# A change to a kernel

A Trainium2 kernel in raw Bass. Each change is traced through the code before it is run; then its result is given, and at the end why.

## The inputs

From the reference program:

~~~python
D_MODEL = 1024
BATCH = 1
SEQ = 1024
DEPTH = 1
GDN_HEADS = 8
GDN_DK = 128
GDN_DV = 128
CONV_K = 4
CHUNK = 64
DSA_HEADS = 8
DSA_DH = 128
KV_RANK = 256
IDX_HEADS = 8
IDX_DIM = 64
TOPK_MAX = 256
Q_BLOCK = 128
NUM_BUCKETS = 32
MAX_DISTANCE = 128
EPS = 1e-6
GDN_W = GDN_HEADS * GDN_DV
DSA_W = DSA_HEADS * DSA_DH
SPLITS = (GDN_HEADS * GDN_DK, GDN_HEADS * GDN_DK, GDN_W,
          GDN_W, GDN_HEADS, GDN_HEADS,
          DSA_W, KV_RANK, DSA_W,
          IDX_HEADS * IDX_DIM, IDX_DIM, IDX_HEADS,
          2 * D_MODEL)
PROJ_W = sum(SPLITS)
kernel_name = 'hybrid_gdn_dsa_gated_merge_block'
_drawn_inputs = setup_inputs
def setup_inputs(seed: int = 0) -> dict:
    key = jax.random.key(seed)
    ks = jax.random.split(key, 20)
    nrm = jax.random.normal
    D = D_MODEL
    x = nrm(ks[0], (BATCH, SEQ, D), jnp.float32)
    c = nrm(ks[1], (BATCH, D), jnp.float32)
    norm_g = 1.0 + 0.02 * nrm(ks[2], (DEPTH, D), jnp.float32)
    w_ada = nrm(ks[3], (DEPTH, D, 3 * D), jnp.float32) * D ** -0.5
    b_ada = 0.01 * nrm(ks[4], (DEPTH, 3 * D), jnp.float32)
    w_in = nrm(ks[5], (DEPTH, D, PROJ_W), jnp.float32) * D ** -0.5
    conv_w = nrm(ks[6], (DEPTH, CONV_K, 2 * GDN_HEADS * GDN_DK + GDN_W), jnp.float32) * CONV_K ** -0.5
    a_log = jnp.log(jax.random.uniform(ks[7], (DEPTH, GDN_HEADS), jnp.float32, 1.0, 16.0))
    dt = jnp.exp(jax.random.uniform(ks[8], (DEPTH, GDN_HEADS), jnp.float32,
                                    math.log(1e-3), math.log(1e-1)))
    dt_bias = jnp.log(jnp.expm1(dt))
    gdn_norm_g = 1.0 + 0.02 * nrm(ks[9], (DEPTH, GDN_DV), jnp.float32)
    w_o_gdn = nrm(ks[10], (DEPTH, GDN_W, D), jnp.float32) * GDN_W ** -0.5
    kv_norm_g = 1.0 + 0.02 * nrm(ks[11], (DEPTH, KV_RANK), jnp.float32)
    w_uk = nrm(ks[12], (DEPTH, KV_RANK, DSA_HEADS, DSA_DH), jnp.float32) * KV_RANK ** -0.5
    w_uv = nrm(ks[13], (DEPTH, KV_RANK, DSA_HEADS, DSA_DH), jnp.float32) * KV_RANK ** -0.5
    w_o_dsa = nrm(ks[14], (DEPTH, DSA_W, D), jnp.float32) * DSA_W ** -0.5
    w_out = nrm(ks[15], (DEPTH, D, D), jnp.float32) * D ** -0.5
    rel_bias = 0.5 * nrm(ks[16], (NUM_BUCKETS, DSA_HEADS), jnp.float32)
    final_g = 1.0 + 0.02 * nrm(ks[17], (D,), jnp.float32)
    return {'x': x, 'c': c, 'norm_g': norm_g, 'w_ada': w_ada, 'b_ada': b_ada, 'w_in': w_in,
            'conv_w': conv_w, 'a_log': a_log, 'dt_bias': dt_bias, 'gdn_norm_g': gdn_norm_g,
            'w_o_gdn': w_o_gdn, 'kv_norm_g': kv_norm_g, 'w_uk': w_uk, 'w_uv': w_uv,
            'w_o_dsa': w_o_dsa, 'w_out': w_out, 'rel_bias': rel_bias, 'final_g': final_g}
def setup_inputs(seed=0):
    import zlib
    import numpy as np
    out = dict(_drawn_inputs(seed))
    spreads = {}
    factors = {'norm_g': 5.61,
     'b_ada': 6.559,
     'gdn_norm_g': 28.98,
     'kv_norm_g': 8.0,
     'rel_bias': 3.61,
     'final_g': 7.96}
    for name, (base, spread) in spreads.items():
        noise = np.random.default_rng([zlib.crc32(name.encode()), seed]).standard_normal(out[name].shape)
        drawn = base * np.exp(spread * noise) if base else spread * noise
        out[name] = __import__('jax').numpy.asarray(drawn.astype(out[name].dtype))
    for name, factor in factors.items():
        out[name] = (out[name] * factor).astype(out[name].dtype)
    return out
~~~

## The kernel

This version passes the check below. Parts that the changes do not touch are left out, as marked.

~~~python
import concourse.bass as bass
from concourse import mybir
from contextlib import ExitStack
import itertools
import numpy as np
F32 = mybir.dt.float32
F16 = mybir.dt.float16
BF16 = mybir.dt.bfloat16
ALU = mybir.AluOpType
ACT = mybir.ActivationFunctionType
AX = mybir.AxisListType
P = 128
T = 1024
D = 1024
NT = T // P
KD = D // P
H = 8
# ... lines 18 to 24 left out
SHRINK = 1.0 / 16
# ... lines 26 to 65 left out
def phase_front(nc, g):
    with ExitStack() as ctx:
        sb = lambda n, s, d=F32: ctx.enter_context(nc.sbuf_tensor("a_" + n, s, d))
        sem = lambda n: nc.alloc_semaphore("a_" + n)
        win = g.w_in[0].rearrange("(k p) n -> p k n", p=P)
        bank = lambda k: g.ps[:, k * BANK:(k + 1) * BANK]
# ... lines 72 to 83 left out
        quarter = lambda half, keys: h32[:, half, 4 * keys:4 * keys + 4]
# ... lines 85 to 126 left out
        place_of = lambda i: (0, GROUPS[0].index(i)) if i in GROUPS[0] else (1, GROUPS[1].index(i))
# ... lines 128 to 141 left out
        proj, kept, first_sum, second_sum, third_sum, gated, stored = (
            sem("proj"), sem("kept"), sem("first_sum"), sem("second_sum"), sem("third_sum"), sem("gated"), g.stored)
# ... lines 144 to 169 left out
        def _(sp):
# ... lines 171 to 220 left out
            for u in range(UNITS):
# ... lines 222 to 239 left out
                if u == UNITS - 1:
                    sp.wait_ge(masked, len(RANKED))
                    sp.dma_start(g.mask_dram, mask).then_inc(mask_out, 16)
# ... lines 243 to 252 left out
        def _(pool):
# ... lines 254 to 258 left out
            for n, block_of in ((2, quarter(0, 0)), (3, quarter(0, 1))):
# ... lines 260 to 316 left out
        def _(pe):
# ... lines 318 to 422 left out
            def index(k):
                if k == 0:
                    pe.wait_ge(ql_ok, 6)
                    pe.wait_ge(twin_low, 32)
                elif k == 1:
                    pe.wait_ge(ql_ok, 8)
                    pe.wait_ge(kl_ok, 2)
                elif k == 2:
                    pe.wait_ge(kl_ok, 2)
                    pe.wait_ge(small_t_ok, 2)
                elif k == 3:
                    pe.wait_ge(small_ok, 2)
                    pe.wait_ge(rows_ok, 1)
                elif k == 5:
                    pe.wait_ge(twin_high, 32)
                if k >= 4:
                    pe.wait_ge(acc, done_by[k - 4])
                def products(i, e):
                    rows, tok = slice(64 * (e % 2), 64 * (e % 2) + 64), slice(i * P, (i + 1) * P)
                    for c0, c1 in ((c0, min((i + 1) * P, c0 + BANK)) for c0 in range(0, (i + 1) * P, BANK)):
                        at = k % 4 * T + c0 + BANK * (i == 2)
                        for step, (a, b) in enumerate(((q_hi, k_hi), (q_hi, k_lo), (q_lo, k_hi))):
                            last = nc.tensor.matmul(g.ps[:, at:at + c1 - c0], a[rows, e // 2, tok], b[rows, c0:c1], start=step == 0, stop=step == 2)
                            if step == 2 and (i >= 6 or c1 == (i + 1) * P):
                                last.then_inc(dots, 1)
                            yield
                for _ in itertools.zip_longest(*(products(i, e) for i, e in items[k])):
                    pass
# ... lines 451 to 454 left out
            index(0)
            for k in range(1, len(items)):
                index(k)
# ... lines 458 to 462 left out
            def product(u, x, of, b, first):
                w_h, w_l, (o_h, o_l) = op_hi[u % 2][:, x], op_lo[u % 2][:, x], of
                if u < 4:
                    for j in range(4):
                        tok, out = slice(j * P, (j + 1) * P), g.ps[:, b * BANK + j * P:b * BANK + (j + 1) * P]
                        for k in range(4):
                            nc.tensor.matmul(out, o_h[:, k, tok], w_h[:, k], start=first and j == 0 and k == 0, stop=False, skip_group_check=True)
                            nc.tensor.matmul(out, o_h[:, k, tok], w_l[:, k], start=False, stop=False, skip_group_check=True)
                            last = nc.tensor.matmul(out, o_l[:, k, tok], w_h[:, k], start=False, stop=k == 3, skip_group_check=True)
                else:
                    for k in range(4):
                        nc.tensor.matmul(bank(b), w_h[:, k], o_h[:, k], start=first and k == 0, stop=False, skip_group_check=True)
                        nc.tensor.matmul(bank(b), w_h[:, k], o_l[:, k], start=False, stop=False, skip_group_check=True)
                        last = nc.tensor.matmul(bank(b), w_l[:, k], o_h[:, k], start=False, stop=k == 3, skip_group_check=True)
                last.then_inc(proj, 1)
# ... lines 478 to 503 left out
            for u in range(UNITS):
# ... lines 505 to 519 left out
                product(u, A11, B11, x, True)
# ... lines 521 to 523 left out
                product(u, A12, B21, y, True)
# ... lines 525 to 529 left out
                product(u, S2, T2, x, False)
# ... lines 531 to 535 left out
                product(u, S1, T1, z, True)
                aside(u, 3)
                pe.wait_ge(kept, 4 * u + 2)
                product(u, S3, T3, x, False)
                aside(u, 4)
                pe.wait_ge(kept, 4 * u + 3)
                product(u, S4, B22, z, False)
                aside(u, 5)
                pe.wait_ge(kept, 4 * u + 4)
                product(u, A22, T4, x, False)
# ... lines 546 to 551 left out
        def _(act):
# ... lines 553 to 610 left out
            def high_t(n):
                act.wait_ge(t_ok, n + 1)
                nc.scalar.copy(t_hi[n], (quarter(1, 1), quarter(1, 0), quarter(0, 0), quarter(0, 1))[n]).then_inc(t_cast, 1)
# ... lines 614 to 654 left out
            def keep(u, count, to, bank_of, free=None):
                act.wait_ge(proj, 7 * u + count)
# ... lines 657 to 680 left out
            for u in range(UNITS):
# ... lines 682 to 694 left out
                if 2 <= v < UNITS:
                    act.wait_ge(w_in[v % 2], 16 * (v // 2 + 1))
                    act.wait_ge(proj, 7 * u)
# ... lines 698 to 714 left out
                act.wait_ge(proj, 7 * u + 4)
# ... lines 716 to 736 left out
                act.wait_ge(proj, 7 * u + 7)
# ... lines 738 to 744 left out
        def _(dve):
# ... lines 746 to 851 left out
            b11, b12, b21, b22 = quarter(0, 0), quarter(1, 0), quarter(0, 1), quarter(1, 1)
# ... lines 853 to 991 left out
            def middle(u):
                dve.wait_ge(proj, 7 * u + 2)
                dve.wait_ge(kept, 4 * u + 1)
                nc.vector.tensor_tensor(slot_of(u, C11), bank(3 * (u % 2) + 1), slot_of(u, C11), ALU.add).then_inc(first_sum, 1)
            def ending(u):
                dve.wait_ge(proj, 7 * u + 6)
# ... lines 998 to 1067 left out
def phase_delta(nc, g, block):
    with ExitStack() as ctx:
        sb = lambda n, s, d=F32: ctx.enter_context(nc.sbuf_tensor("e_" + n, s, d))
        sem = lambda n: nc.alloc_semaphore("e_" + n)
# ... lines 1072 to 1098 left out
        s_pos, s_neg = sb("s_pos", [P, NT, H]), sb("s_neg", [P, NT, H])
        unseen = g.const[:, K_AFTER:K_AFTER + P]
        state, r_sb, n_sb = (g.shared[:, 7 * T + 256 * n:7 * T + 256 * (n + 1)].rearrange("p (c t) -> p c t", c=2) for n in (1, 2, 3))
        w_in = g.piece_in
        diag_out, diag_pool, lb_in = sem("diag_out"), sem("diag_pool"), [sem(f"lb_in{n}") for n in range(4)]
        qh_ok, ql_ok, q_out = sem("qh_ok"), sem("ql_ok"), [sem("q_out0"), sem("q_out1")]
        (w_cast, w_ready, proj, raw_ok, pad, conv, silu, consts, row_in, span_ok, gam_ok, kt, sqk, kd_ok, kk, s_ok, at_ok, sub, base_ok, b2_ok, turned, flip_ok,
         sk_ok, vt, vs_ok, qt, sqq, qk, attn_ok, xm, x16_ok, tx, up, x_ok, t_ok) = (
            sem(n) for n in "w_cast w_ready proj raw_ok pad conv silu consts row_in span_ok gam_ok kt sqk kd_ok kk s_ok at_ok sub base_ok b2_ok turned flip_ok "
            "sk_ok vt vs_ok qt sqq qk attn_ok xm x16_ok tx up x_ok t_ok".split())
        (z_in, gn_in, mean, rms, rms_inv, gated, out_turned, ah_ok, al_ok, ck_ok, norm_mm, norm_rt, norm_ok, ct_ok, cth_ok, lift_in, lift_h, lift_l,
         mask_in, ct_l, bg_in, acc, gate_mm, gate_row, gate_out, q_back, m_ok) = (
            sem(n) for n in "z_in gn_in mean rms rms_inv gated out_turned ah_ok al_ok ck_ok norm_mm norm_rt norm_ok ct_ok cth_ok lift_in lift_h lift_l "
            "mask_in ct_l bg_in acc gate_mm gate_row gate_out q_back m_ok".split())
        wg_in = [sem(f"wg_in{k}") for k in range(KD)]
        ga_in, m_out = [sem(f"ga_in{n}") for n in range(4)], [sem(f"m_out{n}") for n in range(4)]
        g.near_bias, g.ck_read, g.near_ok = norm_rt, ck_ok, lift_h
        g.m_ok, g.m_out, g.q_back, g.gate_row, g.mask_read, g.lift_l, g.ct_split, g.ga_in, g.wg_in = m_ok, m_out, q_back, gate_row, mask_in, lift_l, ct_l, ga_in, wg_in
        ks, r_ok, tr, n_ok, qs_ok, kdv, st_ok, o_ok, oss = ([sem(n + "0"), sem(n + "1")] for n in "ks r_ok tr n_ok qs_ok kdv st_ok o_ok oss".split())
        bank = lambda k: g.ps[:, k * BANK:(k + 1) * BANK]
        tiles = lambda k: bank(k).rearrange("p (i n) -> p i n", n=P)
        short = lambda k: bank(k).rearrange("p (i n) -> p i n", n=64)
        at = lambda k, i: g.ps[:, k * BANK + i * P:k * BANK + (i + 1) * P]
        half_at = lambda k, i: g.ps[:, k * BANK + i * 64:k * BANK + (i + 1) * 64]
        edge = lambda half, part, i: g.ps[:, (2 + half) * BANK + part * 256 + i * 32:(2 + half) * BANK + part * 256 + (i + 1) * 32]
        edges = lambda half, part, rows: g.ps[rows, (2 + half) * BANK + part * 256:(2 + half) * BANK + (part + 1) * 256].rearrange("p (i n) -> p i n", n=32)
        quadrant = lambda half: slice(64 * half, 64 * half + 64)
        even, odd = (lambda half, e=e: slice(64 * half + 32 * e, 64 * half + 32 * e + 32) for e in range(2))
        win = g.w_in[0].rearrange("(k p) n -> p k n", p=P)
        wo = g.w_o_gdn[0].rearrange("(k p) n -> p k n", p=P)
        ones = g.const[:, K_ONES:K_ONES + P]
        ident = g.const[:, K_ID:K_ID + P]
        ORDER = (1, 2, 0)
        QUERY, LATENT, OUT = 3 * H, 4 * H, 4 * H + 2
        PIECES = OUT + KD
        END = 8 * PIECES + 4
        a = g.o[:].bitcast(F16).rearrange("p h (n t) -> p h n t", n=2)
        o_tile = lambda h, i: g.o[:, h, i * P:(i + 1) * P]
        ck = raw[:, :, PAD:PAD + T]
        squares = g.yq[:, 0:2 * T].rearrange("p (n t) -> p n t", t=T)
        norm = prep[:, 2]
# ... lines 1140 to 1145 stand in the diff
            e = u - FIRST - 2 * (h % 2)
            return e // 2 if e >= 0 and e % 2 == 0 and e // 2 < 3 * NT else None
        def before(h, each):
            return h // 2 * each
        def staged(n):
            return raw[:, n % 2, PAD:PAD + BANK].bitcast(F16).rearrange("p (two t) -> p two t", two=2)
        def blocks(t, w, second):
            return t.rearrange("p i (c two w) -> p i c two w", two=2, w=w)[:, :, :, second]
        def columns(t, w, second):
            return t.rearrange("p (c two w) -> p c two w", two=2, w=w)[:, :, second]
        @block.sync
        def _(sp):
            def load(m):
                sp.wait_ge(w_ready, m - 2)
                h, nn = divmod(m, 3)
                if m >= OUT:
                    src = wo[:, :, (m - OUT) * P:(m - OUT + 1) * P]
                else:
                    c0 = (C_Q, C_K, C_V)[ORDER[nn]] + h * P if h < H else C_QB + (m - QUERY) * P if m < LATENT else C_CKV + (m - LATENT) * P
                    src = win[:, :, c0:c0 + P]
                sp.dma_start(w32[:], src).then_inc(w_in, 16)
            def diagonal(h):
                sp.wait_ge(at_ok, NT * (h + 1))
                if h:
                    sp.wait_ge(base_ok, h)
                for b in range(NT if h else NT // 2):
                    rows = slice(b * BASE, (b + 1) * BASE)
                    sp.dma_start(g.diag_dram[b], a_t[h % 2][rows, :, rows]).then_inc(diag_out, 16)
                sp.wait_ge(diag_out, 16 * (NT * h + NT // 2))
                if h == 0:
                    sp.wait_ge(diag_pool, 16 * NT // 2)
                sp.wait_ge(gam_ok, 2 * h + 2)
                if h:
                    sp.wait_ge(xm, 3 * h - 2)
                each = BASE * NT * BASE // 4
                for n in range(4):
                    sp.dma_start(lb[:, n * each:(n + 1) * each],
                                 bass.AP(g.diag_dram.tensor, n * each, [[4 * each, NT], [0, BASE], [1, each]])).then_inc(lb_in[n], 16)
            def row_load(h):
                if h:
                    sp.wait_ge(base_ok, h)
                sp.dma_start(lb[:, T:2 * T], bass.AP(g.by_head_dram.tensor, h * T, [[0, P], [1, T]])).then_inc(row_in, 16)
            def gate_load(h):
                if h:
                    sp.wait_ge(out_turned, 16 * h)
                sp.dma_start(zb[:], g.z_dram[:, h * P:(h + 1) * P].rearrange("(i p) d -> p i d", p=P)).then_inc(z_in, 16)
            def turn_out(h):
                sp.wait_ge(al_ok, h + 1)
                sp.dma_start_transpose(a[:, h].rearrange("p n (i t) -> p (n i) t", t=P), out_parts).then_inc(out_turned, 16)
            def product(n):
                return g.m_dram[n // 2 * P:(n // 2 + 1) * P, n % 2 * BANK:(n % 2 + 1) * BANK]
            row_load(0)
            sp.dma_start(gn[:], g.gdn_norm_g[0].rearrange("(p o) -> p o", o=1)).then_inc(gn_in, 16)
            for q in range(2):
                sp.dma_start(kvg[:, q:q + 1], g.kv_norm_g[0, q * P:(q + 1) * P].rearrange("(p o) -> p o", o=1)).then_inc(gn_in, 16)
            for slot in range(END):
                if slot == 75:
                    for n in range(8):
                        sp.wait_ge(g.stored[n], 16 * 8)
                if slot % SLOTS == 11 and 0 <= (slot - 83) // SLOTS < H:
                    gate_load((slot - 83) // SLOTS)
                if slot % 8 == 6 and slot // 8 + 3 < PIECES:
                    load(slot // 8 + 3)
                if slot % SLOTS == 6 and 0 <= (slot - 102) // SLOTS < H:
                    turn_out((slot - 102) // SLOTS)
                if slot % SLOTS == 15 and slot < SLOTS * H:
                    diagonal(slot // SLOTS)
                if slot % SLOTS == 23 and slot // SLOTS + 1 < H:
                    row_load(slot // SLOTS + 1)
                if slot % 4 == 3 and 2 * QUERY <= slot // 4 < 2 * LATENT:
                    n = slot // 4 - 2 * QUERY
                    sp.wait_ge(ql_ok, n + 1)
                    sp.dma_start(g.q_dram[:, :, n // 2, n % 2 * BANK:(n % 2 + 1) * BANK], staged(n)).then_inc(q_out[n % 2], 16)
                if slot == 212:
                    sp.wait_ge(attn_ok, 2 * H)
                    sp.wait_ge(xm, 3 * H)
                    sp.dma_start(lift, g.w_uk[0].rearrange("(q p) h d -> p q (h d)", p=P)).then_inc(lift_in, 16)
# ... lines 1223 to 1237 stand in the diff
                    sp.wait_ge(lift_l, 2)
                    sp.dma_start(lift.rearrange("p n (h t) -> p (n h) t", t=NEAR),
                                 bass.AP(g.rows_dram.tensor, 0, [[1, P], [K_BUCKETS, H], [1, NEAR]])).then_inc(lift_in, 16)
                if slot in (304, 310, 316, 322):
                    n, part = divmod((slot - 304) // 6, 2)
                    four = slice(4 * part, 4 * part + 4)
                    sp.wait_ge(acc, 1 + KD)
                    sp.dma_start((g.q_hi, g.q_lo)[n][:, four], g.q_dram[:, n, four]).then_inc(q_back, 16)
                if slot % 4 == 0 and 0 <= (slot - 260) // 4 < 16:
                    n = (slot - 260) // 4
                    if n < 4:
                        sp.wait_ge(base_ok, H)
# ... lines 1250 to 1260 stand in the diff
            sp.wait_ge(mask_in, 16)
            sp.wait_ge(q_back, 64)
            for e in range(4):
                sp.wait_ge(m_out[e], 16 * 4)
        @block.gpsimd
        def _(pool):
            def substitute(h):
                EACH = 2 * (BASE - 1) + 1
                table = lb[:].rearrange("p (j t i) -> p j t i", t=NT, i=BASE)
                pool.wait_ge(b2_ok, h)
                nc.gpsimd.tensor_copy(tc, g.const[:, K_UNIT:K_UNIT + BASE].unsqueeze(1).broadcast_to([P, NT, BASE])).then_inc(sub, 1)
                for j in range(BASE - 1):
                    left = BASE - 1 - j
                    part = tmp[:, 0:NT * left].rearrange("p (t i) -> p t i", i=left)
                    if j % 4 == 0:
                        pool.wait_ge(lb_in[j // 4], 16 * (h + 1))
                    pool.wait_ge(sub, EACH * h + 2 * j + 1)
                    nc.gpsimd.tensor_tensor(part, table[:, j, :, j + 1:BASE], tc[:, :, j:j + 1].broadcast_to([P, NT, left]), ALU.mult).then_inc(sub, 1)
                    pool.wait_ge(sub, EACH * h + 2 * j + 2)
                    last = nc.gpsimd.tensor_tensor(tc[:, :, j + 1:BASE], tc[:, :, j + 1:BASE], part, ALU.subtract)
                    last.then_inc(sub, 1)
                pool.wait_ge(sub, EACH * (h + 1))
                pool.nop().then_inc(base_ok, 1)
            def spans(h):
                shape = [P, NT, P]
                pool.wait_ge(row_in, 16 * (h + 1))
                nc.gpsimd.tensor_tensor(span, span, g.csum[:, :, h:h + 1].broadcast_to(shape), ALU.subtract).then_inc(span_ok, 1)
                if h == 0:
                    pool.wait_ge(consts, 1)
                pool.wait_ge(span_ok, 2 * h + 1)
                nc.gpsimd.tensor_tensor(span, span, unseen.unsqueeze(1).broadcast_to(shape), ALU.add).then_inc(span_ok, 1)
            spans(0)
            def split_lift(hi, lo, n):
                pool.wait_ge(lift_in, 16 * n)
                nc.gpsimd.tensor_copy(hi, lift).then_inc(lift_h, 1)
                pool.wait_ge(lift_h, n)
                nc.gpsimd.tensor_tensor(lo, lift, hi, ALU.subtract).then_inc(lift_l, 1)
            for slot in range(END):
                if slot == 15:
                    pool.wait_ge(at_ok, NT)
# ... lines 1301 to 1315 left out
        def _(act):
            def evict(h, j):
# ... lines 1318 to 1320 left out
                act.wait_ge(proj, 6 * h + j + 1)
# ... lines 1322 to 1376 left out
            def query(n):
                act.wait_ge(proj, 6 * H + n + 1)
# ... lines 1379 to 1383 left out
            def latent(n):
                b, half = divmod(n, 2)
                cols = slice(half * BANK, (half + 1) * BANK)
                act.wait_ge(proj, 2 * LATENT + n + 1)
# ... lines 1388 to 1399 left out
            def output_high(h, half):
                act.wait_ge(gated, NT * h + 4 * half + 4)
                cols = slice(half * BANK, (half + 1) * BANK)
                nc.scalar.mul(out_parts[:, cols], g.o[:, h, cols], SHRINK).then_inc(ah_ok, 1)
            def cast(m):
                act.wait_ge(w_in, 16 * (m - 1))
                if m >= 3:
                    act.wait_ge(proj, 2 * (m - 2))
                if m == OUT:
                    act.wait_ge(gn_in, 48)
                if m >= OUT:
# ... lines 1411 to 1416 left out
            for slot in range(END):
# ... lines 1418 to 1452 left out
                if slot % 8 == 4 and 3 <= slot // 8 + 2 < PIECES:
# ... lines 1454 to 1456 left out
                if slot % 4 == 3 and 2 * LATENT <= slot // 4 < 2 * OUT:
# ... lines 1458 to 1479 left out
        def _(dve):
# ... lines 1481 to 1485 left out
            def rest(m):
                dve.wait_ge(w_cast, m - 1)
                if m >= OUT:
# ... lines 1489 to 1594 left out
            for slot in range(END):
# ... lines 1596 to 1674 left out
                        lengths(h, 1)
                    if u == 13:
                        scales(h)
                    if u in (44, 45):
                        keys(h, u - 44)
                    if u in (8, 9, 10):
                        convolve(h, 0, u - 8)
                    if u in (15, 16, 17, 23, 24, 25):
                        convolve(h, (u - 7) // 8, (u - 7) % 8)
                if slot % 8 == 5 and 3 <= slot // 8 + 2 < PIECES:
                    rest(slot // 8 + 2)
                for h in heads(slot):
                    if slot - SLOTS * h == 101:
                        dve.wait_ge(ah_ok, 2 * h + 2)
                        nc.vector.scalar_tensor_tensor(out=out_parts[:, T:2 * T], in0=g.o[:, h], scalar=SHRINK, in1=out_parts[:, 0:T],
                                                       op0=ALU.mult, op1=ALU.subtract).then_inc(al_ok, 1)
                if slot % 4 == 3 and 2 * QUERY <= slot // 4 < 2 * LATENT:
                    n = slot // 4 - 2 * QUERY
                    dve.wait_ge(qh_ok, n + 1)
                    nc.vector.scalar_tensor_tensor(out=staged(n)[:, 1], in0=bank(n % 2), scalar=P ** -0.5, in1=staged(n)[:, 0],
                                                   op0=ALU.mult, op1=ALU.subtract).then_inc(ql_ok, 1)
                if slot in (289, 290):
                    n = slot - 289
                    dve.wait_ge(norm_ok, 4)
                    dve.wait_ge(gn_in, 48)
                    dve.wait_ge(ck_ok, 8)
                    nc.vector.scalar_tensor_tensor(out=ck[:, n], in0=ck[:, n], scalar=kvg[:, n:n + 1], in1=norm,
                                                   op0=ALU.mult, op1=ALU.mult).then_inc(ct_ok, 1)
                if slot in (291, 292):
                    n = slot - 291
                    dve.wait_ge(cth_ok, n + 1)
                    nc.vector.tensor_tensor(g.ct_lo[:, n], ck[:, n], g.ct_hi[:, n], ALU.subtract).then_inc(ct_l, 1)
                if slot in range(272, 304, 4):
                    k = (slot - 272) // 4
                    if k == 0:
                        dve.wait_ge(bg_in, 16)
                    dve.wait_ge(wg_in[k], 16)
                    dve.wait_ge(acc, 1 + k)
                    nc.vector.scalar_tensor_tensor(out=g.acc, in0=w_gate[k], scalar=g.sc_col[:, k:k + 1], in1=g.acc,
                                                   op0=ALU.mult, op1=ALU.add).then_inc(acc, 1)
# ... lines 1715 to 1727 stand in the diff
                    nc.vector.reciprocal(norm[:, cols], norm[:, cols]).then_inc(norm_ok, 1)
        @block.tensor
        def _(pe):
            mm = nc.tensor.matmul
            def project(slot):
# ... lines 1733 to 1738 stand in the diff
                        pe.wait_ge(w_ready, m - 1)
                    if 2 <= n < 2 * QUERY + 2:
                        pe.wait_ge(raw_ok, 2 * (n - 1))
                    elif 2 <= n < 2 * LATENT + 2:
                        pe.wait_ge(ql_ok, n - 2 * QUERY - 1)
                    elif 2 <= n < 2 * OUT + 2:
                        pe.wait_ge(ck_ok, 2 * (n - 2 * LATENT - 1))
                    elif n >= 2:
                        pe.wait_ge(m_ok, n - 2 * OUT - 1)
                cols = slice(half * BANK, (half + 1) * BANK)
                if m == OUT and half == 0:
                    pe.wait_ge(out_turned, 16 * (2 * quarter + 2))
                if n == 0:
                    if quarter == 3:
                        pe.nop().then_inc(proj, 1)
                    return
                for k in (2 * quarter, 2 * quarter + 1):
                    x_hi, x_lo = (a[:, k, 0, cols], a[:, k, 1, cols]) if m >= OUT else (g.h_hi[:, k, cols], g.h_lo[:, k, cols])
                    last = three(nc.tensor, bank(half), w_hi[:, m % 3, k], w_lo[:, m % 3, k], x_hi, x_lo, k == 0, k == KD - 1)
                if quarter == 3:
                    last.then_inc(proj, 1)
            def products(h, half):
                pe.wait_ge(silu, 3 * h + 1)
                if h:
                    pe.wait_ge(attn_ok, 2 * (h - 1) + half + 1)
                for t in range(4):
                    tok = slice((4 * half + t) * P, (4 * half + t + 1) * P)
                    last = mm(at(4 + half, t), ky[:, h % 4, tok], ky[:, h % 4, tok], start=True, stop=True)
                last.then_inc(kk, 1)
            def turn_v(h, half):
                pe.wait_ge(silu, 3 * h + 2)
                if h + 1 < H:
                    pe.wait_ge(at_ok, NT * (h + 1) + 4 * half + 4)
                else:
                    pe.wait_ge(attn_ok, 2 * h + half + 1)
                for t in range(4):
                    i = 4 * half + t
                    last = nc.tensor.transpose(at(4 + half, t), vy[h % 2][:, i * P:(i + 1) * P], ident)
                last.then_inc(vt, 1)
            def turn_k(h, half):
# ... lines 1779 to 1885 left out
                            products(h, half)
                    if u == 44:
                        outer64(h)
                    if u == 42:
                        middle64(h)
                    if u == 40:
                        outer32(h)
                    if u == 38:
                        middle32(h)
                    if u == 36:
                        outer16(h)
                    if u == 34:
                        middle16(h)
                if slot == 274:
                    pe.wait_ge(ck_ok, 8)
                    pe.wait_ge(t_ok, H)
                    for half in range(HALVES):
                        for b in range(2):
                            last = mm(bank(2 + half), ones, squares[:, b, half * BANK:(half + 1) * BANK], start=(b == 0), stop=(b == 1))
                    last.then_inc(norm_mm, 1)
                if slot == 310:
                    pe.wait_ge(lift_l, 3)
                    pe.wait_ge(kdv[0], 4 * NT)
                    pe.wait_ge(kdv[1], 4 * NT)
                    for h in range(H):
                        to = g.ps[:, 4 * BANK + h * NEAR:4 * BANK + (h + 1) * NEAR]
                        mm(to, g.flip_h[:], g.bias_hi[:, h], start=True, stop=False)
                        last = mm(to, g.flip_h[:], g.bias_lo[:, h], start=False, stop=True)
                    last.then_inc(norm_mm, 1)
                if slot == 318:
                    pe.wait_ge(acc, 1 + KD)
                    pe.wait_ge(norm_rt, 1)
                    for half in range(HALVES):
                        last = mm(bank(2 + half)[0:1], ones[:, 0:1], g.acc[:, half * BANK:(half + 1) * BANK], start=True, stop=True)
                    last.then_inc(gate_mm, 1)
PROJECT_BANK = (5, 7, 0, 1, 2, 3, 4, 6)
def project_rows(nc, g, s, b, half, k):
    n = 4 * s + 2 * b + half
    cols = slice(half * BANK, (half + 1) * BANK)
    at = PROJECT_BANK[n] * BANK
# ... lines 1926 to 1939 stand in the diff
                    last.then_inc(proj, 1)
def phase_merge(nc, g, block):
    with ExitStack() as ctx:
        sb = lambda n, s, d=F32: ctx.enter_context(nc.sbuf_tensor("i_" + n, s, d))
        sem = lambda n: nc.alloc_semaphore("i_" + n)
        w32, w_hi, w_lo = g.w32, g.w_hi, g.w_lo
        flat = g.o[:].rearrange("p h t -> p (h t)")
        v_hi = flat[:, 0:4 * T].bitcast(F16).rearrange("p (k n) -> p k n", n=D)
        v_lo = flat[:, 4 * T:8 * T].bitcast(BF16).rearrange("p (k n) -> p k n", n=D)
        b_hi, b_lo = g.q_hi, g.q_lo
        m_hi, m_lo = g.h_hi, g.h_lo
        gb, m1 = (g.arena[:, 2 * n * T:2 * (n + 1) * T].rearrange("p (s t) -> p s t", t=BANK) for n in range(2))
        x, y = (g.arena[:, (4 + 2 * n) * T:(6 + 2 * n) * T].rearrange("p (s t) -> p s t", t=D) for n in range(2))
        fg, gate = g.arena[:, 8 * T:9 * T], g.arena[:, 9 * T:10 * T]
        ss, tail = sb("ss", [P, 4]), sb("tail", [P, 4])
        w_in, w_cast, w_ready = g.w_in_dsa, sem("w_cast"), g.w_ready
        fg_in, proj, free = sem("fg_in"), sem("proj"), sem("free")
        gb_in, m_in, GB_BEFORE, M_BEFORE = g.ga_in, g.wg_in, 64, 16
        split_ok = sem("split_ok")
        summed, hi_ok, lo_ok = sem("summed"), sem("hi_ok"), sem("lo_ok")
        out_mm, gate_ok, res, sq_ok, mean, root, inv, done = (sem(n) for n in "out_mm gate_ok res sq_ok mean root inv done".split())
        x_in, y_out = [sem("x_in0"), sem("x_in1")], [sem("y_out0"), sem("y_out1")]
        bank = lambda k: g.ps[:, k * BANK:(k + 1) * BANK]
        wo, wv = g.w_o_dsa[0].rearrange("(k p) n -> p k n", p=P), g.w_out[0].rearrange("(k p) n -> p k n", p=P)
        PARTS = ((0, BANK), (BANK, BANK + BANK // 2), (BANK + BANK // 2, D))
        order = [("v", 0), ("v", 1), ("o", 2), ("v", 2), ("o", 3), ("v", 3)]
        def attention_left(engine):
            engine.wait_ge(g.b_l, NT * H // 2)
            engine.wait_ge(g.pv, NT * H // 2)
        @block.sync
        def _(sp):
            attention_left(sp)
            def load(j):
                which, u = order[j]
                sp.dma_start(w32[:, j % 2], (wo if which == "o" else wv)[:, :, u * UNIT:(u + 1) * UNIT]).then_inc(w_in[j % 2], 16)
            load(0)
            load(1)
            for i in range(2):
                sp.dma_start(x[:, i], g.x[0, i * P:(i + 1) * P, :]).then_inc(x_in[i], 16)
            sp.dma_start(fg, g.final_g.partition_broadcast(P)).then_inc(fg_in, 16)
# ... lines 1980 to 2005 left out
        def _(pool):
            attention_left(pool)
            for j, (which, u) in enumerate(order):
                pool.wait_ge(w_in[j % 2], 16 * (j // 2 + 2))
                if which == "o":
                    pool.wait_ge(proj, 4 * (u - 1))
# ... lines 2012 to 2021 left out
        def _(pe):
            project_blocks(nc, pe, g, w_ready, proj, free)
# ... lines 2024 to 2041 left out
        def _(act):
            attention_left(act)
            with act.Fori(0, 2) as t:
                for n in range(8):
                    b, half = divmod(n, 2)
                    act.wait_ge(summed, t * 8 + n + 1)
                    nc.scalar.mul(m_hi[:, bass.ds(t * 4 + b, 1), half * BANK:(half + 1) * BANK], m1[:, n % 4].unsqueeze(1), SHRINK).then_inc(hi_ok, 1)
# ... lines 2049 to 2066 left out
        def _(dve):
            dve.nop().then_inc(free, 8)
            attention_left(dve)
            with dve.Fori(0, 2) as t:
                for n in range(8):
                    b, half = divmod(n, 2)
                    dve.wait_ge(proj, t * 8 + n + 1)
# ... lines 2074 to 2080 left out
                    nc.vector.scalar_tensor_tensor(out=m_lo[at], in0=m1[:, n % 4].unsqueeze(1), scalar=SHRINK,
# ... lines 2082 to 2084 left out
            for i in range(NT - 1):
# ... lines 2086 to 2089 left out
                nc.vector.scalar_tensor_tensor(out=y[:, e], in0=g.ps[:, e * T:(e + 1) * T], scalar=1.0 / SHRINK, in1=gate,
# ... lines 2091 to 2104 left out
            for part, (c0, c1) in enumerate(PARTS):
                cols = slice(c0, c1)
                dve.wait_ge(out_mm, 2 * NT - 1 + part)
                nc.vector.scalar_tensor_tensor(out=y[:, 1, cols], in0=g.ps[:, at[part]:at[part] + c1 - c0], scalar=1.0 / SHRINK, in1=gate[:, cols],
# ... lines 2109 to 2126 left out
def phase_attention(nc, g, block):
    ct_hi, ct_lo, uk_hi, uk_lo, uv_hi, uv_lo, bias = g.ct_hi, g.ct_lo, g.uk_hi, g.uk_lo, g.uv_hi, g.uv_lo, g.bias
    mask, added = g.mask_in, g.added
    q_hi, q_lo = g.q_hi, g.q_lo
    with ExitStack() as ctx:
        sb = lambda n, s, d=F32: ctx.enter_context(nc.sbuf_tensor("l_" + n, s, d))
        sem = lambda n: nc.alloc_semaphore("l_" + n)
# ... lines 2134 to 2148 left out
        (kv, kv_h, kv_l, cut_ok, less_ok, logit, top_ok, exp_ok, inv, high_ok, low_ok, pv, got, b_h, b_l) = (
            sem(n) for n in "kv kv_h kv_l cut_ok less_ok logit top_ok exp_ok inv high_ok low_ok pv got b_h b_l".split())
# ... lines 2151 to 2154 left out
        g.b_l, g.pv, g.w_in_dsa, g.w_ready = b_l, pv, w_in, sem("w_ready")
# ... lines 2156 to 2160 left out
        bank = lambda k: g.ps[:, k * BANK:(k + 1) * BANK]
# ... lines 2162 to 2172 left out
        def delta_left(engine, written):
            engine.wait_ge(g.m_ok, 2 * KD)
            engine.wait_ge(g.gate_row, 1)
            if written:
                for e in range(4):
                    engine.wait_ge(g.m_out[e], 16 * 4)
# ... lines 2179 to 2199 left out
        def _(pe):
            def piece(m):
# ... lines 2202 to 2206 left out
                if m == 0:
                    pe.wait_ge(g.lift_l, 2)
                    pe.wait_ge(g.ct_split, 2)
                    pe.wait_ge(g.m_ok, 2 * KD - 1)
                elif m == 1:
                    pe.wait_ge(g.m_ok, 2 * KD)
# ... lines 2213 to 2225 left out
                        for q in range(2):
                            nc.tensor.matmul(out, ct_hi[:, q, tok], uv_hi[:, q, head], start=i == 0 and q == 0, stop=False, skip_group_check=True)
                            nc.tensor.matmul(out, ct_hi[:, q, tok], uv_lo[:, q, head], start=False, stop=False, skip_group_check=True)
                            last = nc.tensor.matmul(out, ct_lo[:, q, tok], uv_hi[:, q, head], start=False, stop=q == 1, skip_group_check=True)
                last.then_inc(kv, 1)
            def cut(m):
                h, j = divmod(m, 4)
                pe.wait_ge(kv_h, m + 1)
                if m == 4:
                    pe.wait_ge(less_ok, 1)
                if j < 2:
                    last = nc.tensor.matmul(bank(piece_bank(m)), less[:], k_hi[:, h % 2, j * BANK:(j + 1) * BANK], start=False, stop=True, skip_group_check=True)
                else:
                    last = nc.tensor.matmul(bank(piece_bank(m)), less[:], v_hi[:, h % 2, 4 * (j - 2):4 * (j - 1)], start=False, stop=True, skip_group_check=True)
                last.then_inc(cut_ok, 1)
            def logits(n):
                h, i = steps[n]
                if n == 0:
                    pe.wait_ge(g.q_back, 64)
                if n % 2 and n >= 2:
                    pe.wait_ge(top_ok, n - 1)
                elif n >= 4:
                    pe.wait_ge(top_ok, n - 3)
                pe.wait_ge(kv_l, 4 * h + 2)
                tok = slice(i * P, (i + 1) * P)
                at = scores_at(n)
                for c0 in range(0, wide[n], BANK):
                    c1 = min(wide[n], c0 + BANK)
                    out = g.ps[:, at + c0:at + c1]
                    last = three(nc.tensor, out, q_hi[:, h, tok], q_lo[:, h, tok], k_hi[:, h % 2, c0:c1], k_lo[:, h % 2, c0:c1], True, True)
                last.then_inc(logit, 1)
            def values(n):
                h, i = steps[n]
                q = n // 2
                pe.wait_ge(turned[n % 4], TURNED_BEFORE + 16 * (n // 4 + 1))
                pe.wait_ge(kv_l, 4 * h + 4)
                if n % 2 == 0 and q >= 2:
                    pe.wait_ge(got, q - 1)
                for j in range(i + 1):
                    last = three(nc.tensor, out_at(n), v_hi[:, h % 2, j], v_lo[:, h % 2, j], pt(n)[:, j], pt(n)[:, i + 1 + j], j == 0, j == i)
# ... lines 2266 to 2273 stand in the diff
                    project_rows(nc, g, 0, 0, half, k)
            for m in range(4):
                piece(m)
            for q in range(PAIRS + 3):
                for n in (2 * q, 2 * q + 1):
                    if n < N:
                        logits(n)
                if q >= PAIRS:
                    begin_projection(q - PAIRS)
                for n in (2 * (q - 3), 2 * (q - 3) + 1):
                    if n >= 0:
                        values(n)
                if piece_of(q) is not None:
                    piece(piece_of(q))
                if piece_of(q - 1) is not None:
                    cut(piece_of(q - 1))
        @block.scalar
        def _(act):
            delta_left(act, False)
            def piece(m):
                h, j = divmod(m, 4)
                act.wait_ge(kv, m + 1)
                if j < 2:
                    nc.scalar.copy(k_hi[:, h % 2, j * BANK:(j + 1) * BANK], bank(piece_bank(m))).then_inc(kv_h, 1)
                else:
                    nc.scalar.copy(v_hi[:, h % 2, 4 * (j - 2):4 * (j - 1)],
                                   bank(piece_bank(m)).rearrange("p (i d) -> p i d", d=P)).then_inc(kv_h, 1)
            def rest(m):
                h, j = divmod(m, 4)
                act.wait_ge(cut_ok, m - 3)
                act.wait_ge(kv_l, m)
                if j < 2:
                    nc.scalar.copy(k_lo[:, h % 2, j * BANK:(j + 1) * BANK], bank(piece_bank(m))).then_inc(kv_l, 1)
                else:
                    nc.scalar.copy(v_lo[:, h % 2, 4 * (j - 2):4 * (j - 1)],
                                   bank(piece_bank(m)).rearrange("p (i d) -> p i d", d=P)).then_inc(kv_l, 1)
            def soften(n):
                act.wait_ge(top_ok, n + 1)
                nc.scalar.activation(p(n), p(n), ACT.Exp, scale=-1.0, bias=cell(top, n), accum_out=cell(total, n)).then_inc(exp_ok, 1)
            def high(n):
# ... lines 2314 to 2333 left out
        def _(dve):
# ... lines 2335 to 2363 left out
            def gate(q):
                h, i = steps[2 * q]
                dve.wait_ge(pv, q + 1)
                if q >= 2:
                    dve.wait_ge(b_l, q - 1)
# ... lines 2369 to 2385 left out
        def _(pool):
# ... lines 2387 to 2402 left out
            for q in range(PAIRS + 4):
# ... lines 2404 to 2406 left out
                if q >= 4:
# ... lines 2408 to 2411 left out
                    nc.gpsimd.tensor_tensor(two(q_lo[:, h], i), b32[:, (q - 4) % 2], two(q_hi[:, h], i), ALU.subtract).then_inc(b_l, 1)
# ... lines 2413 to 2421 left out
def program(nc, g):
# ... lines 2423 to 2426 left out
    g.mask_dram = scratch("mask", [P, P * NT * (NT + 1) // 2], BF16)
# ... lines 2428 to 2433 left out
    with nc.cleanup_on_exit(), ExitStack() as ctx:
        g.stored = [nc.alloc_semaphore(f"a_stored{n}") for n in range(8)]
# ... lines 2436 to 2453 left out
        part = lambda n, d: g.arena[:, n * T:(n + 1) * T].bitcast(d)
# ... lines 2455 to 2457 left out
        g.mask_in = g.arena[:, 8 * T:8 * T + g.first[NT] // 2].bitcast(BF16)
# ... lines 2459 to 2491 left out
~~~

## The check

Each version is built for the chip and then run in the instruction-level simulator with its race detector on. The run must end, and the outputs must be finite and agree with the reference within bounds. A version can fail by a data race, a semaphore race, a deadlock, NaN or inf, wrong values, a read of memory that it has not written, or a refusal by the build. The simulator fills memory that was never written with NaN and refuses most reads of bytes that still belong to an earlier tile.

## Change 1, to the kernel above

~~~diff
--- before.py
+++ after.py
@@ -1140,6 +1140,10 @@
         lift = prep[:, 0:2]
         ga = lb[:].rearrange("p (n t) -> p n t", t=BANK)
         w_gate = [g.yq[:, (2 + k) * T:(3 + k) * T] for k in range(6)] + [zb[:].rearrange("p i n -> p (i n)"), vy[1]]
+        def outputs(slot):
+            if slot == 8 * OUT + 7:
+                return (0, 1)
+            return (slot // 4 - 2 * OUT,) if slot % 4 == 3 and 8 * OUT + 7 < slot < 8 * PIECES else ()
         def heads(slot):
             return [h for h in range(H) if 0 <= slot - SLOTS * h < 102]
         def step_of(h, u):
@@ -1223,15 +1227,16 @@
                 if slot == 262:
                     sp.wait_ge(kdv[0], 4 * NT)
                     sp.wait_ge(kdv[1], 4 * NT)
-                    sp.dma_start(g.mask_in, g.mask_dram).then_inc(mask_in, 16)
                     sp.wait_ge(acc, 1)
                     sp.dma_start(g.acc[0:1, :], g.b_ada[0:1, 2 * D:3 * D]).then_inc(bg_in, 16)
-                if slot in range(263, 279, 2):
-                    k = (slot - 263) // 2
+                if slot == 286:
+                    sp.dma_start(g.mask_in, g.mask_dram).then_inc(mask_in, 16)
+                if slot in (263, 265, 271, 273, 275, 277, 279, 281):
+                    k = (263, 265, 271, 273, 275, 277, 279, 281).index(slot)
                     if k == 6:
                         sp.wait_ge(out_turned, 16 * H)
                     sp.dma_start(w_gate[k], g.w_ada[0, k * P:(k + 1) * P, 2 * D:3 * D]).then_inc(wg_in[k], 16)
-                if slot == 266:
+                if slot == 271:
                     sp.wait_ge(lift_l, 1)
                     sp.dma_start(lift, g.w_uv[0].rearrange("(q p) h d -> p q (h d)", p=P)).then_inc(lift_in, 16)
                 if slot == 282:
@@ -1250,11 +1255,9 @@
                     else:
                         sp.wait_ge(m_out[n % 4], 16 * (n // 4))
                     sp.dma_start(ga[:, n % 4], g.sig_dram[D + n // 2 * P:D + (n // 2 + 1) * P, n % 2 * BANK:(n % 2 + 1) * BANK]).then_inc(ga_in[n % 4], 16)
-                if slot % 4 == 3 and slot // 4 >= 2 * OUT:
-                    n = slot // 4 - 2 * OUT
-                    if n < 2 * KD:
-                        sp.wait_ge(m_ok, n + 1)
-                        sp.dma_start(product(n), ga[:, n % 4]).then_inc(m_out[n % 4], 16)
+                for n in outputs(slot):
+                    sp.wait_ge(m_ok, n + 1)
+                    sp.dma_start(product(n), ga[:, n % 4]).then_inc(m_out[n % 4], 16)
             sp.wait_ge(gate_row, 1)
             sp.dma_start(g.gate_dram, norm[0:1]).then_inc(gate_out, 16)
             sp.wait_ge(gate_out, 16)
@@ -1715,13 +1718,11 @@
                 if slot == 301:
                     dve.wait_ge(lift_h, 3)
                     nc.vector.tensor_tensor(g.bias_lo, lift.rearrange("p n (h t) -> p (n h) t", t=NEAR), g.bias_hi, ALU.subtract).then_inc(lift_l, 1)
-                if slot % 4 == 3 and slot // 4 >= 2 * OUT:
-                    n = slot // 4 - 2 * OUT
-                    if n < 2 * KD:
-                        dve.wait_ge(proj, 2 * OUT + n + 1)
-                        dve.wait_ge(ga_in[n % 4], 16 * (n // 4 + 1))
-                        nc.vector.scalar_tensor_tensor(out=ga[:, n % 4], in0=bank(n % 2), scalar=1.0 / SHRINK, in1=ga[:, n % 4],
-                                                       op0=ALU.mult, op1=ALU.mult).then_inc(m_ok, 1)
+                for n in outputs(slot):
+                    dve.wait_ge(proj, 2 * OUT + n + 1)
+                    dve.wait_ge(ga_in[n % 4], 16 * (n // 4 + 1))
+                    nc.vector.scalar_tensor_tensor(out=ga[:, n % 4], in0=bank(n % 2), scalar=1.0 / SHRINK, in1=ga[:, n % 4],
+                                                   op0=ALU.mult, op1=ALU.mult).then_inc(m_ok, 1)
                 if slot in range(276, 292, 4):
                     cols = slice((slot - 276) // 4 * 256, (slot - 272) // 4 * 256)
                     dve.wait_ge(norm_rt, 1)
@@ -1733,6 +1734,8 @@
                 m, half, quarter = slot // 8, slot // 4 % 2, slot % 4
                 if m >= PIECES:
                     return
+                if m == OUT:
+                    half, quarter = ((0, 0), (0, 1), (0, 2), (1, 0), (1, 1), (1, 2), (0, 3), (1, 3))[slot % 8]
                 n = 2 * m + half
                 if quarter == 0:
                     if half == 0 and m >= 2:
@@ -1926,14 +1929,15 @@
     return three(nc.tensor, g.ps[:, at:at + BANK], g.w_hi[:, s, k, b * P:(b + 1) * P], g.w_lo[:, s, k, b * P:(b + 1) * P],
                  g.q_hi[:, k, cols], g.q_lo[:, k, cols], k == 0, k == KD - 1)
 def project_blocks(nc, pe, g, w_ready, proj, free):
+    for k in range(KD - 1):
+        project_rows(nc, g, 0, 1, 0, k)
+    pe.wait_ge(g.b_l, NT * H // 2)
     for t in range(2):
         for s in range(2):
             pe.wait_ge(w_ready, t * 2 + s + 1)
             for b in range(2):
-                begun = t == s == b == 0
-                if begun:
-                    pe.wait_ge(g.b_l, NT * H // 2)
                 for half in range(HALVES):
+                    begun = t == s == 0 and (b, half) != (1, 1)
                     pe.wait_ge(free, t * 8 + 4 * s + 2 * b + half + 1)
                     for k in range(KD - 1 if begun else 0, KD):
                         last = project_rows(nc, g, s, b, half, k)
@@ -2266,8 +2270,8 @@
                 if n % 2:
                     last.then_inc(pv, 1)
             def begin_projection(part):
+                pe.wait_ge(b_l, NT // 2 * (2, 5, 7)[part])
                 if part == 0:
-                    pe.wait_ge(b_l, NT * (H - 1) // 2)
                     pe.wait_ge(kv_l, 4 * H)
                     pe.wait_ge(g.w_ready, 1)
                 for k, half in [(k, half) for k in range(KD - 1) for half in range(HALVES)][(0, 4, 9)[part]:(4, 9, 14)[part]]:
~~~

### Trace

1. The hunks in order.
   - New `outputs(slot)`: a slot-to-product map.
   - SP: the `g.mask_in` load moves from slot 262 to 286. The `w_gate` loads move to slots 263, 265, 271, 273, 275, 277, 279, 281. The `w_uv` load into `lift` moves from 266 to 271.
   - SP: the stores `product(n)` from `ga[:, n % 4]`, with `m_ok` waits and `m_out` increments, now follow `outputs`.
   - DVE: the products into `ga[:, n % 4]`, reading bank 0 or 1 and incrementing `m_ok`, now follow `outputs`.
   - PE `project`: for `m == OUT` the halves interleave over banks 0 and 1.
   - `project_blocks`: seven k steps of block (b=1, half=0), bank `PROJECT_BANK[2]` = 0, come before the `b_l` wait, and `begun` widens.
   - `begin_projection`: `b_l` thresholds become 4 × (2, 5, 7).

2. Constants. `QUERY` = 24, `LATENT` = 32, `OUT` = 34, `PIECES` = 42, `END` = 340. The `SLOTS` definition is left out, but 83 % SLOTS must be 11 and 102 % SLOTS must be 6, and slot residue 23 is used, so 24 fits; nothing below depends on it. `8 * OUT + 7` = 279.

3. Indices from `outputs`. Slot 275 gives nothing. Slot 279 gives (0, 1). Slot 283 gives 70 − 68 = 2, slot 307 gives 8, and slot 335 gives 15. All sixteen products appear once, in ascending order. Product 0 moved from slot 275 to 279; the others kept their slots.

4. PE at `m == OUT`. Slots 272 to 279 run (0,0), (0,1), (0,2), (1,0), (1,1), (1,2), (0,3), (1,3). Could half 1 read `a` before the transposed DMA lands? Half 0 waits `out_turned` for 32, 64 and 96 before half 1 reaches quarters 0 to 2, and (0,3) waits for 128 before (1,3). The wait is on full multiples of 16, and the same PE queue carries both halves.
   Do the interleaved groups clear each other's bits? The Trainium skill's PSUM page says `first_mm` clears only the bank of its own output; the groups use banks 0 and 1. The bank's earlier readers are covered: n = 68 waits `ck_ok` 6 and n = 69 waits `ck_ok` 8. That closes it.

5. `proj` counts. Half 0 finishes at slot 278 and half 1 at 279, so `proj` reaches 69 and then 70. DVE at slot 279 waits 69 for n = 0 and 70 for n = 1. PE at slot 280 (n = 70) waits `m_ok` 1, and at 284 waits `m_ok` 2. Consistent among PE and DVE.

6. The SP stream around the moved product. The `ga` ring has four slots, and its loads did not move:
   `if slot % 4 == 0 and 0 <= (slot - 260) // 4 < 16:`, `n = (slot - 260) // 4`, and for n ≥ 4 `sp.wait_ge(m_out[n % 4], 16 * (n // 4))`.
   - Slots 260, 264, 268, 272 load n = 0 to 3, waiting only `base_ok` 8.
   - Slot 276 has n = 4 and waits `m_out[0]` ≥ 16.
   - Slot 280 has n = 5 and waits `m_out[1]` ≥ 16.
   
   Before the change, slot 275 issued `sp.dma_start(product(n), ga[:, n % 4]).then_inc(m_out[n % 4], 16)` for n = 0, one slot before the wait. Now that DMA is issued at slot 279, after slot 276 on the same SP instruction stream.

7. Can another increment satisfy slot 276? `m_out` is freshly made by `sem(f"m_out{n}")` in this phase. SP's last lines wait for `m_out[e]` at 16 × 4, and sixteen products over four semaphores give exactly 64 each. All printed increments are these stores; `phase_attention` only waits on `g.m_out`. Pool and ACT parts are partly left out, but the total of 64 is fully supplied by SP. So `m_out[0]` is 0 when SP reaches slot 276.

8. Does the order within a slot help? At slot 276, `outputs(276)` is empty since 276 % 4 = 0, and 276 is below 279. The loop is a Python loop that emits instructions slot by slot, so the wait precedes the store in SP's program. A wait at the head of the stream holds everything behind it. SP never issues product 0, whose completion is the only source of the 16 it awaits.

9. Effect on others. SP stops at slot 276, before the `w_gate[5]` load at 277, the `w_gate[6]` load at 279 and the mask load at 286. DVE at slot 292 (k = 5) then waits `wg_in[5]` with no issuer. PE at slot 300 (n = 75) waits `m_ok` 6; DVE's n = 4 product at slot 291 waits `ga_in[0]` ≥ 32, never met. The delta phase cannot end.

10. Other moved loads. `w_gate[2]` at 271 precedes its DVE reader at slot 280, guarded by `wg_in[2]`. The `w_uv` load still waits `lift_l` 1, and the bias load at 282 waits `lift_l` 2. The mask load is still awaited by `sp.wait_ge(mask_in, 16)`. No earlier stall is visible in these, though Pool's slot numbers for `split_lift` are left out.

11. `begin_projection`. The fourteen (k, half) items split 4, 5, 5: part 0 uses k 0 and 1, part 1 up to k 4, part 2 up to k 6. With four pair increments per head, `b_l` 8, 20 and 28 cover 2, 5 and 7 heads. `project_blocks` then uses k 0 to 6 after the 28, and k = 7 after 32. Bank 0's last attention use lies partly in left-out lines (`scores_at`, `out_at`), so a conflict there is neither shown nor excluded; it would come later in any case.

12. Weighing. The self-wait of step 6 holds on every schedule: SP waits at slot 276 for a store that it issues only at slot 279. The possible bank 0 matter belongs to a later phase that is never reached. The forecast is a deadlock on SP in `phase_delta`.

Verdict before the run: it deadlocks (chance of passing: 3 in 100).

### Result

The version deadlocked.

~~~text
DeadlockException: Deadlock detected!
simulate(): machine quiescent with 41 timeline(s) still parked — deadlock:
  core 0 I-13464: parked on SemWait { wait: SyncWait { sync_type: semaphore, id: 180, ant_name: Some("e_m_ok"), wait_mode: sem_ge_imm, wait_value: Some(4), wait_reg: None }, receive_overhead_ns: 29 }
  core 0 I-13481: 
~~~

## Trying a fix

Step 6 found it. `e_m_ok` at 4 is PE's wait at slot 292, for n = 73: the stopped SP stream lacks `load(37)`, so DVE parks in `rest(37)` after three products. The message is cut after I-13481. Product 4's load must follow product 0's store.

~~~diff
--- before.py
+++ after.py
@@ -1249,6 +1249,5 @@
                     sp.wait_ge(acc, 1 + KD)
                     sp.dma_start((g.q_hi, g.q_lo)[n][:, four], g.q_dram[:, n, four]).then_inc(q_back, 16)
-                if slot % 4 == 0 and 0 <= (slot - 260) // 4 < 16:
-                    n = (slot - 260) // 4
+                for n in (4, 5) if slot == 280 else ((slot - 260) // 4,) if slot % 4 == 0 and slot != 276 and 0 <= (slot - 260) // 4 < 16 else ():
                     if n < 4:
                         sp.wait_ge(base_ok, H)
~~~

SP issues the stores of products 0 and 1 at slot 279, then waits for both and loads n = 4 and 5 at slot 280. DVE first needs n = 4 at slot 291. Later loads still follow their stores by one slot, and every `ga_in` and `m_out` total stays at 64. The risk left is a hidden fault in the early bank 0 projection or the moved mask load, which rest partly on left-out lines. Chance of passing: 87 in 100.

The patched version passed the check.

The run confirms that the deadlock is gone; the patched version was not run on a chip. The patch cures the fault: load 4 follows the store it waits for. It moves that load four slots later, from 276 to 280, and keeps all of the change. Any place in SP's program after the slot 279 store of product 0 and before SP's own wait for product 4 at slot 291 would do for load 4. That DVE parks in `rest(37)` is likely: the `w_cast` increments are left out. The bank 0 projection and the moved mask load were not tested alone.

## Why change 1 failed

One engine's program is in order, as the code shows; the Trainium skill's DMA page adds that a semaphore wait sits on the issuing sequencer. Before the change, the store of product 0 at slot 275 came one slot ahead of the load at 276 that waits for it, and each later pair kept the same distance. A chip would hang too (not run).

The trace in hindsight. The forecast was right, decided by steps 6 to 8. Step 9 has false words on the consequences: "DVE at slot 292 (k = 5) then waits `wg_in[5]`" and that DVE's n = 4 product at slot 291 "waits `ga_in[0]` ≥ 32". DVE likely parks earlier, at slot 285 in `rest(37)`, since SP's `load(37)` at slot 278 was overlooked. "PE at slot 300 (n = 75) waits `m_ok` 6" is not where PE stops either; it likely parks at slot 292. Step 11's open bank 0 doubt rested on left-out lines; the patched version keeps the same early projection and the simulator accepts it, which settles nothing about a chip.

To carry over. When a store out of a ring buffer is moved to a later slot, check in the issuing engine's program that every wait which needs that store's increment still comes after it. To name where the other engines park, follow everything else that the stalled engine would have issued.
